# A change to a kernel

A Trainium2 kernel in Tile for eight cores. Each change is traced through the code before it is run; then its result is given, and at the end why.

## The inputs

From the reference program:

~~~python
D_MODEL = 1024
BATCH = 1
SEQ = 1024
DEPTH = 1
GRID_W = 64
CTX_LEN = 256
FOUR_WIDTH = D_MODEL // 2
FOUR_GROUPS = 4
FOUR_GROUP_DIM = FOUR_WIDTH // FOUR_GROUPS
RET_WIDTH = D_MODEL // 2
RET_HEAD_DIM = 64
RET_HEADS = RET_WIDTH // RET_HEAD_DIM
RET_CHUNK = 128
D_FF = 4 * D_MODEL
N_MOD = 6
ROPE_BASE = 10000.0
EPS = 1e-6
IN_SPLITS = (FOUR_WIDTH,
             FOUR_WIDTH + RET_WIDTH,
             FOUR_WIDTH + 2 * RET_WIDTH,
             FOUR_WIDTH + 3 * RET_WIDTH,
             FOUR_WIDTH + 4 * RET_WIDTH,
             FOUR_WIDTH + 4 * RET_WIDTH + D_MODEL)
IN_COLS = FOUR_WIDTH + 4 * RET_WIDTH + 2 * D_MODEL
K_OFF = IN_SPLITS[1]
V_OFF = IN_SPLITS[2]
kernel_name = 'hybrid_fourier_retention_dit_block'
_drawn_inputs = setup_float32
def setup_float32(seed: int = 0) -> dict:
    key = jax.random.key(0)
    ks = jax.random.split(key, 18)
    f32 = jnp.float32
    def nrm(k, shape, s):
        return jax.random.normal(k, shape, f32) * s
    logit0 = jnp.log(2.0 ** (5.0 + jnp.arange(RET_HEADS, dtype=f32)) - 1.0)
    return {
        'x': nrm(ks[0], (BATCH, SEQ, D_MODEL), 1.0),
        'c': nrm(ks[1], (BATCH, D_MODEL), 1.0),
        'ctx': nrm(ks[2], (BATCH, CTX_LEN, D_MODEL), 1.0),
        'c_ctx': nrm(ks[3], (D_MODEL,), 1.0),
        'w_ada': nrm(ks[4], (DEPTH, D_MODEL, N_MOD * D_MODEL), 0.5 * D_MODEL ** -0.5),
        'b_ada': nrm(ks[5], (DEPTH, N_MOD * D_MODEL), 0.01),
        'norm1_gain': 1.0 + nrm(ks[6], (DEPTH, D_MODEL), 0.02),
        'w_in': nrm(ks[7], (DEPTH, D_MODEL, IN_COLS), D_MODEL ** -0.5),
        'four_w_out': nrm(ks[8], (DEPTH, FOUR_WIDTH, D_MODEL), FOUR_WIDTH ** -0.5),
        'ret_decay_logit': logit0[None, None, :] + nrm(ks[9], (DEPTH, 2, RET_HEADS), 0.1),
        'ret_gn_gain': 1.0 + nrm(ks[10], (DEPTH, RET_WIDTH), 0.02),
        'ret_w_out': nrm(ks[11], (DEPTH, RET_WIDTH, D_MODEL), RET_WIDTH ** -0.5),
        'w_out': nrm(ks[12], (DEPTH, D_MODEL, D_MODEL), D_MODEL ** -0.5),
        'norm2_gain': 1.0 + nrm(ks[13], (DEPTH, D_MODEL), 0.02),
        'w_mlp1': nrm(ks[14], (DEPTH, D_MODEL, D_FF), D_MODEL ** -0.5),
        'w_mlp2': nrm(ks[15], (DEPTH, D_FF, D_MODEL), D_FF ** -0.5),
        'final_gain': 1.0 + nrm(ks[16], (D_MODEL,), 0.02),
    }
def setup_float32(seed=0):
    import zlib
    import numpy as np
    out = dict(_drawn_inputs(seed))
    spreads = {}
    factors = {'b_ada': 3.456,
     'norm1_gain': 8.0,
     'ret_gn_gain': 8.0,
     'norm2_gain': 17.366,
     'final_gain': 8.21}
    for name, (base, spread) in spreads.items():
        noise = np.random.default_rng([zlib.crc32(name.encode()), seed]).standard_normal(out[name].shape)
        drawn = base * np.exp(spread * noise) if base else spread * noise
        out[name] = jnp.asarray(drawn.astype(out[name].dtype))
    for name, factor in factors.items():
        out[name] = (out[name] * factor).astype(out[name].dtype)
    return out
def setup_inputs():
    return {k: jnp.asarray(v).astype(jnp.bfloat16) for k, v in setup_float32(0).items()}
~~~

## The kernel

This version passes the check below. Parts that the changes do not touch are left out, as marked.

~~~python
import numpy as np
import ml_dtypes
import concourse.bass as bass
from concourse import mybir
BF = mybir.dt.bfloat16
F32 = mybir.dt.float32
I32 = mybir.dt.int32
A = mybir.AluOpType
F = mybir.ActivationFunctionType
AX = mybir.AxisListType
GROUPS = [list(range(8))]
EPS = 1e-6
SEQ, D, FF = 1024, 1024, 512
HALVES = [(0, 64), (64, 64)]
PIECES = [(0, 0, 64), (1, 0, 32), (1, 32, 32)]
def input_shard_spec():
    ax = ("core_a", "core_b", "hbm")
    return {
        "ret_decay_logit": (None, None, ax),
        "ret_gn_gain": (None, ax),
        "w_mlp1": (None, None, ax),
        "w_mlp2": (None, ax, None),
    }
def _tables():
    p = np.arange(128, dtype=np.float64)
    ident = np.eye(128)
# ... lines 27 to 32 left out
    small = np.concatenate([ident, neg.reshape(128, 8), np.full((128, 2), -128.0),
                            ndiff.reshape(128, 256), mask.reshape(128, 256)], 1)
# ... lines 35 to 55 left out
def kernel(tc, ins, outs):
    nc = tc.nc
    V, S, P, T = nc.vector, nc.scalar, nc.gpsimd, nc.tensor
    out = outs[0]
    t_small, t_rope, t_cs, t_dft = _tables()
    c_small = nc.inline_tensor(t_small, name="c_small")
    c_rope = nc.inline_tensor(t_rope, name="c_rope")
    c_cs = nc.inline_tensor(t_cs, name="c_cs")
    c_dft = nc.inline_tensor(t_dft, name="c_dft")
    def mm(o, l, r, start=True, stop=True):
        return T.matmul(o, l, r, start=start, stop=stop)
    def after(a, b):
        tc.add_manual_dep(a.ins, b.ins.name, mybir.DependencyInfo(mybir.DependencyClass.Sync, mybir.DependencyReason.DATA), reason="order")
    with (
        tc.sbuf_pool(name="sb", bufs=1) as sb,
        tc.sbuf_pool(name="wk", bufs=2) as wk,
        tc.psum_pool(name="pb", bufs=6) as pb,
        tc.psum_pool(name="psm", bufs=2) as psm,
        tc.manual_schedule(engines={mybir.EngineType.PE, mybir.EngineType.Activation, mybir.EngineType.DVE}),
    ):
        def ps(shape, dt=F32):
            return pb.tile(shape, dt, name="pb", tag="pb")
        def ps_sm(shape, dt=F32):
            return psm.tile(shape, dt, name="sm", tag="sm")
        pid = nc.sync.partition_id()
        small = sb.tile([128, 650], BF, name="small")
        cin = sb.tile([128, 2, 8], BF, name="cin")
        xown = sb.tile([128, D], BF, name="xown")
        cown = sb.tile([32, D], BF, name="cown")
        wa1 = wk.tile([128, 8, 256], BF, name="wa1", tag="hid")
        wag = sb.tile([128, 8, 128], BF, name="wag", tag="r2e")
        wa2 = wk.tile([128, 8, 384], BF, name="wa2", tag="part")
        ba1 = sb.tile([128, 2], BF, name="ba1")
        bag = sb.tile([128, 1], BF, name="bag")
        ba2 = sb.tile([128, 3], BF, name="ba2")
        gain1 = sb.tile([128, 8], BF, name="gain1")
        gain2 = sb.tile([128, 8], BF, name="gain2")
        lgt = sb.tile([128, 2], BF, name="lgt")
        gng = sb.tile([128, 64], BF, name="gng")
        fgain = sb.tile([64, D], BF, name="fgain")
        wu = wk.tile([128, 8, 128], BF, name="wu", tag="ob")
        cst = sb.tile([128, 128], BF, name="cst")
        wq = sb.tile([128, 8, 256], BF, name="wq")
        wcs = sb.tile([128, 8, 128], BF, name="wcs")
        wgate = wk.tile([128, 8, 256], BF, name="wgate", tag="hid")
        rope = sb.tile([128, 3, 8, 32], BF, name="rope")
        dft = wk.tile([128, 2, 2, 4, 256], BF, name="dft", tag="part")
        w4 = sb.tile([128, 4, D], BF, name="w4")
        wr = sb.tile([128, 4, D], BF, name="wr")
        wo = sb.tile([128, 8, D], BF, name="wo")
        w1 = sb.tile([128, 8, FF], BF, name="w1")
        w2 = sb.tile([128, 4, D], BF, name="w2")
        x2d = ins["x"][0]
        w_ada = ins["w_ada"][0].rearrange("(p k) n -> p k n", k=8)
        w_in = ins["w_in"][0].rearrange("(k p) n -> p k n", p=128)
        b_ada = ins["b_ada"][0]
        Y = nc.sync
        def slow(eng, o, i):
            return eng.dma_start(out=o, in_=i, allow_slow_non_contiguous=True)
        S.dma_start(out=cin[:, 0, :], in_=ins["c"][0].rearrange("(p k) -> p k", k=8))
        S.dma_start(out=cin[:, 1, :], in_=ins["c_ctx"][:].rearrange("(p k) -> p k", k=8))
        slow(S, lgt[:], ins["ret_decay_logit"][0, :, 0].partition_broadcast(128))
        S.dma_start(out=small[:], in_=c_small[:])
        slow(S, gain1[:], ins["norm1_gain"][0].rearrange("(k p) -> p k", p=128))
        Y.dma_start(out=xown[:], in_=x2d[bass.ds(pid * 128, 128), :])
        Y.dma_start(out=cown[:], in_=ins["ctx"][0, bass.ds(pid * 32, 32), :])
        Y.dma_start(out=wa1[:], in_=w_ada[:, :, bass.ds(pid * 256, 256)])
        slow(Y, ba1[:], b_ada[bass.ds(pid * 256, 256)].rearrange("(b p) -> p b", p=128))
        for j in range(4):
            Y.dma_start(out=wq[:, :, j * 64:(j + 1) * 64], in_=w_in[:, :, bass.ds(512 + 512 * j + pid * 64, 64)])
        late = []
        def load(o, i):
            late.append(slow(Y, o, i))
        load(wu[:], w_in[:, :, bass.ds((pid // 2) * 128, 128)])
        load(cst[:], c_cs[bass.ds(pid, 1)].rearrange("o p f -> (o p) f"))
        load(rope[:], c_rope[:].rearrange("p (a t f) -> p a t f", a=3, t=8))
        load(gng[:], ins["ret_gn_gain"][0].partition_broadcast(128))
        load(wgate[:], w_in[:, :, bass.ds(2560 + pid * 256, 256)])
        dv = c_dft[:].rearrange("p i c (s m) -> p i c s m", s=4)
        for i in range(2):
            load(dft[:, i], dv[:, i])
        w4v = ins["four_w_out"][0].rearrange("(q a) n -> q a n", a=4)
        wrv = ins["ret_w_out"][0].rearrange("(q a) n -> q a n", a=4)
        for i in range(2):
            load(w4[:, 2 * i:2 * i + 2], w4v[:, 2 * i:2 * i + 2])
        for i in range(2):
            load(wr[:, 2 * i:2 * i + 2], wrv[:, 2 * i:2 * i + 2])
        load(wag[:], w_ada[:, :, bass.ds(2048 + pid * 128, 128)])
        load(bag[:], b_ada[bass.ds(2048 + pid * 128, 128)].rearrange("(b p) -> p b", p=128))
        wov = ins["w_out"][0].rearrange("(k p) n -> p k n", p=128)
        for h in range(4):
            load(wo[:, 2 * h:2 * h + 2, :], wov[:, 2 * h:2 * h + 2, :])
        for h in range(2):
            load(wa2[:, 4 * h:4 * h + 4, :], w_ada[:, 4 * h:4 * h + 4, bass.ds(3072 + pid * 384, 384)])
        load(ba2[:], b_ada[bass.ds(3072 + pid * 384, 384)].rearrange("(b p) -> p b", p=128))
        load(gain2[:], ins["norm2_gain"][0].rearrange("(k p) -> p k", p=128))
        w1v = ins["w_mlp1"][0].rearrange("(k p) n -> p k n", p=128)
        w2v = ins["w_mlp2"][0].rearrange("(k p) n -> p k n", p=128)
        for h in range(2):
            load(w1[:, 4 * h:4 * h + 4, :], w1v[:, 4 * h:4 * h + 4, :])
        for h in range(2):
            load(w2[:, 2 * h:2 * h + 2, :], w2v[:, 2 * h:2 * h + 2, :])
        load(fgain[:], ins["final_gain"][:].partition_broadcast(64))
        ident = small[:, 0:128]
        neg = small[:, 128:136].rearrange("p (a b) -> p a b", a=2)
        neg128 = small[:, 136:138]
        ndiff = small[:, 138:394].rearrange("p (a b) -> p a b", a=2)
        mask = small[:, 394:650].rearrange("p (a b) -> p a b", a=2)
        ones = sb.tile([128, 128], BF, name="ones")
        V.memset(ones[:], 1.0)
        mhalf = sb.tile([128, 8], F32, name="mhalf")
        V.memset(mhalf[:], -0.5)
        wz = sb.tile([128, 512], BF, name="wz")
        V.memset(wz[:], 0.0)
        wjunk = sb.tile([128, 1], F32, name="wjunk")
        def rsqrt(o, v, shape, nm):
            a = wk.tile(shape, F32, name=nm + "_a")
            V.tensor_scalar(out=o.bitcast(I32), in0=v.bitcast(I32), scalar1=-0.5, scalar2=float(0x5F3759DF), op0=A.mult, op1=A.add)
            for _ in range(2):
                V.scalar_tensor_tensor(out=a[:], in0=o, scalar=-0.5, in1=o, op0=A.mult, op1=A.mult)
                V.tensor_tensor(out=a[:], in0=a[:], in1=v, op=A.mult)
                V.scalar_tensor_tensor(out=o, in0=a[:], scalar=1.5, in1=o, op0=A.add, op1=A.mult)
        mg = sb.tile([128, 8, 4], F32, name="mg")
        xg = sb.tile([128, 4, 8, 2, 128], BF, name="xg", tag="big0")
        cg = sb.tile([128, 8, 8, 32], BF, name="cg", tag="r4a")
        ga = sb.tile([128, 8, 2, 128], BF, name="ga")
        fg = sb.tile([128, 4, 128], BF, name="fg")
        zg = sb.tile([128, 4, 128], BF, name="zg")
        mgg = sb.tile([128, 8, 1], F32, name="mgg")
        A2 = "R (a p) S f -> S (R p) a f"
        shared = [mg[:], xg[:], cg[:], ga[:], fg[:], zg[:], mgg[:]]
        with tc.collective(replica_groups=GROUPS, shared_outs=shared, sems=10) as cc:
            sems = list(cc.sems)
            def send(dst, src, **kw):
                s = sems.pop()
                inc = cc.remote_dma_broadcast_einops(dst, src, remote_sem=s, **kw)
                cc.wait_inc(s, inc, acquire=[dst])
            def warm(n):
                wp = ps_sm([128, 512])
                for _ in range(n):
                    mm(wp[:], ones[:], wz[:])
            ec = sb.tile([128, 2, 8], F32, name="ec")
            cs = sb.tile([128, 8, 2], BF, name="cs")
            sp = sb.tile([128, 2], F32, name="sp")
            e0 = sb.tile([128, 2], F32, name="e0")
            ssq = sb.tile([128, 2], F32, name="ssq")
            rr = sb.tile([128, 2], F32, name="rr")
            S.activation(wjunk[:], mhalf[:, 0:1], F.Exp)
            warm(11)
            S.activation(ec[:], cin[:], F.Exp, scale=-1.0)
            V.tensor_scalar(out=ec[:], in0=ec[:], scalar1=1.0, scalar2=None, op0=A.add)
            V.reciprocal(out=ec[:], in_=ec[:])
            V.tensor_tensor(out=cs[:].rearrange("p k c -> p c k"), in0=ec[:], in1=cin[:], op=A.mult)
            S.activation(e0[:], lgt[:], F.Abs)
            S.activation(e0[:], e0[:], F.Exp, scale=-1.0)
            V.tensor_scalar(out=sp[:], in0=lgt[:], scalar1=-1.0, scalar2=0.0, op0=A.mult, op1=A.max)
            sq_own = wk.tile([128, D], BF, name="sq_own", tag="junk")
            S.activation(sq_own[:], xown[:], F.Square, accum_out=ssq[:, 0:1])
            V.tensor_scalar(out=ssq[:, 0:1], in0=ssq[:, 0:1], scalar1=1.0 / D, scalar2=EPS, op0=A.mult, op1=A.add)
            P.tensor_tensor(out=rr[:, 0:1], in0=ssq[:, 0:1], in1=mhalf[:, 0:1], op=A.pow)
            xs = sb.tile([128, D], BF, name="xs", tag="r2d")
            V.tensor_scalar(out=xs[:], in0=xown[:], scalar1=rr[:, 0:1], scalar2=None, op0=A.mult)
            S.activation(e0[:], e0[:], F.Ln, bias=1.0)
            xsT = sb.tile([128, 8, 128], BF, name="xsT")
            txs = ps([128, 8, 128], BF)
            for k in range(8):
                T.transpose(txs[:, k, :], xs[:, k * 128:(k + 1) * 128], ident)
            S.copy(xsT[:, 0:4], txs[:, 0:4])
            sq_ctx = wk.tile([32, D], BF, name="sq_ctx", tag="junk")
            V.tensor_copy(xsT[:, 4:8], txs[:, 4:8])
            gate_ = V.tensor_tensor(out=sp[:], in0=sp[:], in1=e0[:], op=A.add)
            for dma in late:
                after(dma, gate_)
            pay = sb.tile([128, 4], F32, name="pay")
            mp1 = ps_sm([128, 2, 2])
            for b in range(2):
                for k in range(8):
                    mm(mp1[:, b, :], wa1[:, k, b * 128:(b + 1) * 128], cs[:, k, :], k == 0, k == 7)
            V.tensor_tensor(out=pay[:].rearrange("p (b c) -> p b c", c=2), in0=mp1[:],
                            in1=ba1[:].unsqueeze(2).broadcast_to([128, 2, 2]), op=A.add)
            for i in range(4):
                send(xg[:, i], xsT[:, 2 * i:2 * i + 2, :], repeat="R p k f -> S p R k f")
                if i == 0:
                    send(mg[:], pay[:], repeat="R p f -> S p R f")
            V.scalar_tensor_tensor(out=sq_ctx[:], in0=cown[:], scalar=1.0, in1=cown[:], op0=A.mult, op1=A.mult, accum_out=ssq[0:32, 1:2])
            V.tensor_scalar(out=ssq[0:32, 1:2], in0=ssq[0:32, 1:2], scalar1=1.0 / D, scalar2=EPS, op0=A.mult, op1=A.add)
            P.tensor_tensor(out=rr[0:32, 1:2], in0=ssq[0:32, 1:2], in1=mhalf[0:32, 0:1], op=A.pow)
            cxs = sb.tile([32, D], BF, name="cxs", tag="r2f")
            V.tensor_scalar(out=cxs[:], in0=cown[:], scalar1=rr[0:32, 1:2], scalar2=None, op0=A.mult)
            cxT = sb.tile([128, 8, 32], BF, name="cxT")
            tcx = ps([128, 8, 32], BF)
            for k in range(8):
                T.transpose(tcx[:, k, :], cxs[:, k * 128:(k + 1) * 128], ident[0:32, 0:32])
            V.tensor_copy(cxT[:], tcx[:])
            send(cg[:], cxT[:], repeat="R p k f -> S p R k f")
            warm(8)
            dec = sb.tile([128, 2, 4], F32, name="dec")
            cd = sb.tile([128, 1], F32, name="cd")
            dexp = sb.tile([128, 2, 128], F32, name="dexp")
            for v in range(2):
                S.activation(dec[:, v, :], neg[:, v, :], F.Exp, scale=sp[:, v:v + 1])
                S.activation(dexp[:, v, :], ndiff[:, v, :], F.Exp, scale=sp[:, v:v + 1])
                h = slice(64 * v, 64 * v + 64)
                S.activation(cd[h, :], neg128[h, 0:1], F.Exp, scale=sp[h, v:v + 1])
            S.activation(wjunk[:], mhalf[:, 0:1], F.Sigmoid)
            P.tensor_tensor(out=dexp[:], in0=dexp[:], in1=mask, op=A.mult)
            dmat = sb.tile([128, 128], F32, name="dmat")
            P.tensor_tensor(out=dmat[:], in0=dexp[:, 0, :], in1=dexp[:, 1, :], op=A.add)
            g1m = sb.tile([128, 2, 8], F32, name="g1m")
# ... lines 265 to 268 left out
            qdec = sb.tile([128, 2], F32, name="qdec")
            V.tensor_scalar(out=qdec[:], in0=dec[:, :, 0], scalar1=0.125, scalar2=None, op0=A.mult)
            def sh(k, v):
                return mg[:, k // 2, (k % 2) * 2 + v:(k % 2) * 2 + v + 1]
            def hT(k, t):
                return xg[:, k // 2, t, k % 2, :]
            hcT = sb.tile([128, 8, 256], BF, name="hcT", tag="r4b")
            qa = sb.tile([128, 8, 256], BF, name="qa", tag="r4d")
            za = sb.tile([128, 8, 128], BF, name="za")
            for k in range(8):
                xk = xg[:, k // 2, :, k % 2, :]
                V.tensor_scalar(out=xk, in0=xk, scalar1=g1m[:, 0, k:k + 1], scalar2=sh(k, 0), op0=A.mult, op1=A.add)
            pas = [ps([128, 2, 256]) for _ in range(4)]
            for k in range(8):
                for t in range(8):
                    m = mm(pas[t // 2][:, t % 2, :], hT(k, t), wq[:, k, :], k == 0 and t % 2 == 0, k == 7 and t % 2 == 1)
            for k in range(8):
                o, i = hcT[:, k, :].rearrange("p (r f) -> p r f", r=8), cg[:, :, k, :]
                if k < 2:
                    S.activation(o, i, F.Identity, scale=g1m[:, 1, k:k + 1], bias=sh(k, 1))
                else:
                    (P if k < 5 else V).tensor_scalar(out=o, in0=i, scalar1=g1m[:, 1, k:k + 1], scalar2=sh(k, 1), op0=A.mult, op1=A.add)
            for j in range(4):
                if j % 2 == 0:
                    S.copy(qa[:, 2 * j:2 * j + 2, :], pas[j][:])
                else:
                    V.tensor_copy(qa[:, 2 * j:2 * j + 2, :], pas[j][:])
            kvc = sb.tile([128, 2, 64], BF, name="kvc")
            kcfb = sb.tile([128, 2, 2, 64], BF, name="kcfb")
            pcs = ps_sm([128, 2, 128])
            for t in range(2):
                for k in (0, 1, 5, 6, 7, 2, 3, 4):
                    mm(pcs[:, t, :], hcT[:, k, t * 128:(t + 1) * 128], wq[:, k, 64:192], k == 0, k == 4)
            wut = wk.tile([128, 8, 128], BF, name="wut", tag="ob")
            wut_ps = ps([128, 8, 128], BF)
            for k in range(8):
                T.transpose(wut_ps[:, k, :], wu[:, k, :], ident)
            S.copy(wut[:], wut_ps[:])
            sga = sb.tile([128, 8, 2, 128], BF, name="sga", tag="r4e")
            def gates(c, j):
                pg_ = ps([128, 4, 128])
                for k in range(8):
                    mm(pg_[:], wgate[:, k, j * 128:(j + 1) * 128], xg[:, k // 2, 4 * c:4 * c + 4, k % 2, :], k == 0, k == 7)
                S.activation(sga[:, 4 * c:4 * c + 4, j, :], pg_[:], F.Sigmoid)
            qkr = sb.tile([128, 8, 2, 2, 32], BF, name="qkr")
            kfb = sb.tile([128, 8, 2, 64], BF, name="kfb", tag="r2a")
            qfb = sb.tile([128, 8, 2, 64], BF, name="qfb", tag="r2b")
            gg = sb.tile([128, 8, 64], BF, name="gg")
            sg = sb.tile([128, 8, 64], BF, name="sg")
            def rotary(h):
# ... lines 319 to 321 left out
                rp = wk.tile([128, 4, 2, 2, 32], BF, name="rp")
                V.tensor_tensor(out=rp[:].rearrange("p t a h f -> p t (a h) f"), in0=src.rearrange("p t (x f) -> p t x f", x=4),
                                in1=rope[:, 0, ts, :].unsqueeze(2).broadcast_to([128, 4, 4, 32]), op=A.mult)
                ru = wk.tile([128, 4, 2, 2, 32], BF, name="ru")
# ... lines 326 to 328 left out
                for v in range(2):
                    V.tensor_scalar(out=kfb[:, ts, v, :], in0=qkr[:, ts, 1].rearrange("p t h f -> p t (h f)"), scalar1=dec[:, v, 1:2], scalar2=None, op0=A.mult)
            def qdecay(h):
                ts = slice(h * 4, h * 4 + 4)
                for v in range(2):
                    S.activation(qfb[:, ts, v, :], qkr[:, ts, 0].rearrange("p t h f -> p t (h f)"), F.Copy, scale=qdec[:, v:v + 1])
            kv_ps = ps_sm([128, 8, 64])
            def kvs(h):
                for t in range(h * 4, h * 4 + 4):
                    mm(kv_ps[:, t, :], kfb[:, t].rearrange("p v f -> p (v f)"), qa[:, t, 128:192])
            qkT = sb.tile([128, 2, 2, 2, 128], BF, name="qkT", tag="r4c")
            qfbT = sb.tile([128, 8, 128], BF, name="qfbT")
            am = sb.tile([128, 8, 128], BF, name="am")
            def qk_T(h):
                tq = ps([128, 2, 2, 128], BF)
                for i in range(2):
                    for e in range(2):
                        for a in range(2):
                            T.transpose(tq[64 * e:64 * e + 64, i, a, :], qkr[:, 4 * h + 2 * i + e, a].rearrange("p h f -> p (h f)"), ident)
                S.copy(qkT[:, h], tq[:])
            def qfb_T(h):
                tq = ps([128, 4, 128], BF)
                for t in range(4):
                    T.transpose(tq[:, t, :], qfb[:, 4 * h + t].rearrange("p v f -> p (v f)"), ident)
                S.copy(qfbT[:, 4 * h:4 * h + 4], tq[:])
            def scores(h):
                scs = [ps([128, 2, 128]) for _ in range(2)]
                for i in range(2):
                    for e in range(2):
                        sl = slice(64 * e, 64 * e + 64)
                        mm(scs[e][:, i, :], qkT[sl, h, i, 1, :], qkT[sl, h, i, 0, :])
                return scs
            def decay_scores(h, scs):
                for e in range(2):
                    V.tensor_tensor(out=am[:, 4 * h:4 * h + 4, :].rearrange("p (i e) f -> p e i f", e=2)[:, e], in0=scs[e][:],
                                    in1=dmat[:].unsqueeze(1).broadcast_to([128, 2, 128]), op=A.mult)
# ... lines 365 to 394 left out
            st = sb.tile([128, 8, 64], F32, name="st")
            stb = sb.tile([128, 8, 64], BF, name="stb")
# ... lines 397 to 415 left out
            osq = sb.tile([128, 8, 64], BF, name="osq")
            S.activation(osq[:], o_ps[:], F.Square)
            gates(1, 0)
            def z(j):
                return za[:, 2 * j:2 * j + 2, :]
            fa = sb.tile([128, 4, 2, 128], BF, name="fa", tag="r2c")
            fs = sb.tile([128, 4, 2, 128], BF, name="fs", tag="r2f")
            for i, (j0, j1, op) in enumerate([(0, 2, A.add), (0, 2, A.subtract), (1, 3, A.add), (1, 3, A.subtract)]):
                P.tensor_tensor(out=fa[:, i], in0=z(j0), in1=z(j1), op=op)
            oss = sb.tile([128, 8], F32, name="oss")
            orr = sb.tile([128, 8], F32, name="orr")
            zt = sb.tile([128, 8, 64], BF, name="zt")
            zz = sb.tile([128, 8, 64], BF, name="zz")
# ... lines 429 to 434 left out
            zT = sb.tile([64, 1024], BF, name="zT")
# ... lines 436 to 448 left out
            fT = sb.tile([64, 1024], BF, name="fT")
# ... lines 450 to 463 left out
            payg = sb.tile([128, 1], F32, name="payg")
# ... lines 465 to 470 left out
        xoT = sb.tile([128, 8, 128], BF, name="xoT", tag="r2d")
# ... lines 472 to 475 left out
        ya = sb.tile([128, 8, 128], BF, name="ya", tag="r2a")
        yb = sb.tile([128, 8, 128], BF, name="yb", tag="r2b")
        yy = sb.tile([128, 8, 128], BF, name="yy", tag="r2c")
# ... lines 479 to 489 left out
        mg2 = sb.tile([128, 8, 3], F32, name="mg2")
        mgf = mg2[:].rearrange("p r b -> p (r b)")
        sh2, sc2, g2c = (mgf[:, 8 * i:8 * i + 8] for i in range(3))
        hg = [sb.tile([128, 8, 8, r], BF, name=f"hg{i}", tag=f"hg{i}" if r == 64 else "r4" + " ab"[i]) for i, (_, _, r) in enumerate(PIECES)]
        pg = [sb.tile([128, 8, 8, r], BF, name=f"pg{i}", tag=f"pg{i}" if r == 64 else "r4" + " cd"[i]) for i, (_, _, r) in enumerate(PIECES)]
        og = sb.tile([128, 8, D], BF, name="og", tag="big0")
        NP = len(PIECES)
        with tc.collective(replica_groups=GROUPS, shared_outs=[og[:], mg2[:]] + [t[:] for t in hg + pg], sems=4 * NP + 1) as cc:
            sems = list(cc.sems)
            def send(dst, src, **kw):
                s = sems.pop()
                inc = cc.remote_dma_broadcast_einops(dst, src, remote_sem=s, **kw)
                cc.wait_inc(s, inc, acquire=[dst])
            x1 = sb.tile([128, 8, 128], F32, name="x1", tag="r4e")
            for c, (o, r) in enumerate(HALVES):
                y2 = ps([128, 8, r])
                for d in range(8):
                    for k in range(8):
                        mm(y2[:, d, :], wo[:, k, d * 128:(d + 1) * 128], yy[:, k, o:o + r], k == 0, k == 7)
                x1c = x1[:, :, o:o + r]
                V.tensor_tensor(out=x1c, in0=y2[:], in1=g1c.unsqueeze(2).broadcast_to([128, 8, r]), op=A.mult)
                V.tensor_tensor(out=x1c, in0=x1c, in1=xoT[:, :, o:o + r], op=A.add)
                sq = wk.tile([128, 8, r], BF, name="sq")
                S.activation(sq[:], x1c, F.Square)
                ss = ps_sm([128, r])
                for k in range(8):
                    mm(ss[:], ones[:], sq[:, k, :], k == 0, k == 7)
                vv = wk.tile([128, r], F32, name="vv")
                r2 = wk.tile([128, r], F32, name="r2")
                V.tensor_scalar(out=vv[:], in0=ss[:], scalar1=1.0 / D, scalar2=EPS, op0=A.mult, op1=A.add)
                rsqrt(r2[:], vv[:], [128, r], "rn2")
                for i, (ci, po, pr) in enumerate(PIECES):
                    if ci != c:
                        continue
                    h2 = sb.tile([128, 8, pr], BF, name=f"h2_{i}")
                    V.tensor_tensor(out=h2[:], in0=x1[:, :, o + po:o + po + pr], in1=r2[:, po:po + pr].unsqueeze(1).broadcast_to([128, 8, pr]), op=A.mult)
                    send(hg[i][:], h2[:], repeat="R p k f -> S p R k f")
            pay2 = sb.tile([128, 3], F32, name="pay2")
            mp2 = ps_sm([128, 3])
            for b in range(3):
                for k in range(8):
                    mm(mp2[:, b:b + 1], wa2[:, k, b * 128:(b + 1) * 128], cs[:, k, 0:1], k == 0, k == 7)
            V.tensor_tensor(out=pay2[:], in0=mp2[:], in1=ba2[:], op=A.add)
            send(mg2[:], pay2[:], repeat="R p f -> S p R f")
            G2 = sb.tile([128, 8], F32, name="G2")
            V.scalar_tensor_tensor(out=G2[:], in0=sc2, scalar=1.0, in1=gain2[:], op0=A.add, op1=A.mult)
            sh2b = sb.tile([128, 8], BF, name="sh2b")
            V.tensor_copy(sh2b[:], sh2)
            b1_ps = ps_sm([128, 4])
            for f in range(4):
                for k in range(8):
                    mm(b1_ps[:, f:f + 1], w1[:, k, f * 128:(f + 1) * 128], sh2b[:, k:k + 1], k == 0, k == 7)
            for k in range(8):
                V.tensor_scalar(out=w1[:, k, :], in0=w1[:, k, :], scalar1=G2[:, k:k + 1], scalar2=None, op0=A.mult)
            b1 = sb.tile([128, 4], F32, name="b1")
            V.tensor_copy(b1[:], b1_ps[:])
            def mlp(i):
                r = PIECES[i][2]
                R = 8 * r
                hid = wk.tile([128, 4, 8, r], BF, name="hid", tag="hid")
                for f in range(4):
                    p1 = ps([128, 8, r])
                    for k in range(8):
                        mm(p1[:], w1[:, k, f * 128:(f + 1) * 128], hg[i][:, :, k, :], k == 0, k == 7)
                    hr = wk.tile([128, 8, r], BF, name="hr")
                    S.activation(hr[:], p1[:], F.Relu, bias=b1[:, f:f + 1])
                    V.tensor_tensor(out=hid[:, f], in0=hr[:], in1=hr[:], op=A.mult)
                part = wk.tile([128, 2, 8, 4, r], BF, name="part", tag="part")
                for d in range(8):
                    p2 = ps([128, 8, r])
                    for f in range(4):
                        mm(p2[:], w2[:, f, d * 128:(d + 1) * 128], hid[:, f], f == 0, f == 3)
                    if d % 2 == 0:
                        S.copy(part[:, d // 4, :, d % 4, :], p2[:])
                    else:
                        V.tensor_copy(part[:, d // 4, :, d % 4, :], p2[:])
                    if d % 4 == 3:
                        send(pg[i][:, :, d - 3:d + 1, :], part[:, d // 4], rearrange="R P S D F -> S P R D F")
            def tail(i):
                c, po, r = PIECES[i]
                o = HALVES[c][0] + po
                sm = ps([128, 8, r])
                for R_ in range(8):
                    mm(sm[:], ident, pg[i][:, R_], R_ == 0, R_ == 7)
                x2 = wk.tile([128, 8, r], F32, name="x2", tag="junk")
                x2b = wk.tile([128, 8, r], BF, name="x2b")
                V.tensor_tensor(out=x2[:], in0=sm[:], in1=g2c.unsqueeze(2).broadcast_to([128, 8, r]), op=A.mult)
                V.tensor_tensor(out=x2b[:], in0=x2[:], in1=x1[:, :, o:o + r], op=A.add)
                sq2 = wk.tile([128, 8, r], BF, name="sq2", tag="sq")
                S.activation(sq2[:], x2b[:], F.Square)
                s2 = ps_sm([r, 1])
                for k in range(8):
                    mm(s2[:], sq2[:, k, :], ones[:, 0:1], k == 0, k == 7)
                v2 = wk.tile([r, 1], F32, name="v2")
                rf = wk.tile([r, 1], F32, name="rf")
                V.tensor_scalar(out=v2[:], in0=s2[:], scalar1=1.0 / D, scalar2=EPS, op0=A.mult, op1=A.add)
                P.tensor_tensor(out=rf[:], in0=v2[:], in1=mhalf[0:r, 0:1], op=A.pow)
                to = ps([r, 8, 128], BF)
                for k in range(8):
                    T.transpose(to[:, k, :], x2b[:, k, :], ident)
                ob = wk.tile([r, D], BF, name="ob", tag="ob")
                V.scalar_tensor_tensor(out=ob[:], in0=to[:].rearrange("p k f -> p (k f)"), scalar=rf[:], in1=fgain[0:r, :], op0=A.mult, op1=A.mult)
                send(og[o:o + r], ob[:], repeat="R p f -> S p R f")
                Y.dma_start(out=out[0].rearrange("(s p) f -> p s f", p=128)[o:o + r], in_=og[o:o + r])
            for i in range(NP):
                mlp(i)
                if i > 0:
                    tail(i - 1)
            tail(NP - 1)
~~~

## The check

Each version is built for the chip and then run in the instruction-level simulator with its race detector on. The run must end, and the outputs must be finite and agree with the reference within bounds. A version can fail by a data race, a semaphore race, a deadlock, NaN or inf, wrong values, a read of memory that it has not written, or a refusal by the build. The simulator fills memory that was never written with NaN and refuses most reads of bytes that still belong to an earlier tile. Tile gives a tile its slot at its first write; tiles of one tag take their slots in the order in which the code first writes them, while other ready work may be reordered; a deadlock over slots is found when the kernel is built.

## Change 1, to the kernel above

~~~diff
--- before.py
+++ after.py
@@ -71,7 +71,7 @@
         tc.sbuf_pool(name="wk", bufs=2) as wk,
         tc.psum_pool(name="pb", bufs=6) as pb,
         tc.psum_pool(name="psm", bufs=2) as psm,
-        tc.manual_schedule(engines={mybir.EngineType.PE, mybir.EngineType.Activation, mybir.EngineType.DVE}),
+        tc.manual_schedule(engines={mybir.EngineType.PE, mybir.EngineType.Activation, mybir.EngineType.DVE, mybir.EngineType.Pool}),
     ):
         def ps(shape, dt=F32):
             return pb.tile(shape, dt, name="pb", tag="pb")
@@ -92,7 +92,7 @@
         gain2 = sb.tile([128, 8], BF, name="gain2")
         lgt = sb.tile([128, 2], BF, name="lgt")
         gng = sb.tile([128, 64], BF, name="gng")
-        fgain = sb.tile([64, D], BF, name="fgain")
+        fgain = sb.tile([128, 8], BF, name="fgain")
         wu = wk.tile([128, 8, 128], BF, name="wu", tag="ob")
         cst = sb.tile([128, 128], BF, name="cst")
         wq = sb.tile([128, 8, 256], BF, name="wq")
@@ -115,14 +115,14 @@
         S.dma_start(out=cin[:, 0, :], in_=ins["c"][0].rearrange("(p k) -> p k", k=8))
         S.dma_start(out=cin[:, 1, :], in_=ins["c_ctx"][:].rearrange("(p k) -> p k", k=8))
         slow(S, lgt[:], ins["ret_decay_logit"][0, :, 0].partition_broadcast(128))
-        S.dma_start(out=small[:], in_=c_small[:])
-        slow(S, gain1[:], ins["norm1_gain"][0].rearrange("(k p) -> p k", p=128))
+        Y.dma_start(out=small[:], in_=c_small[:])
         Y.dma_start(out=xown[:], in_=x2d[bass.ds(pid * 128, 128), :])
         Y.dma_start(out=cown[:], in_=ins["ctx"][0, bass.ds(pid * 32, 32), :])
         Y.dma_start(out=wa1[:], in_=w_ada[:, :, bass.ds(pid * 256, 256)])
         slow(Y, ba1[:], b_ada[bass.ds(pid * 256, 256)].rearrange("(b p) -> p b", p=128))
         for j in range(4):
             Y.dma_start(out=wq[:, :, j * 64:(j + 1) * 64], in_=w_in[:, :, bass.ds(512 + 512 * j + pid * 64, 64)])
+        slow(Y, gain1[:], ins["norm1_gain"][0].rearrange("(k p) -> p k", p=128))
         late = []
         def load(o, i):
             late.append(slow(Y, o, i))
@@ -155,7 +155,7 @@
             load(w1[:, 4 * h:4 * h + 4, :], w1v[:, 4 * h:4 * h + 4, :])
         for h in range(2):
             load(w2[:, 2 * h:2 * h + 2, :], w2v[:, 2 * h:2 * h + 2, :])
-        load(fgain[:], ins["final_gain"][:].partition_broadcast(64))
+        load(fgain[:], ins["final_gain"][:].rearrange("(k p) -> p k", p=128))
         ident = small[:, 0:128]
         neg = small[:, 128:136].rearrange("p (a b) -> p a b", a=2)
         neg128 = small[:, 136:138]
@@ -175,6 +175,10 @@
                 V.scalar_tensor_tensor(out=a[:], in0=o, scalar=-0.5, in1=o, op0=A.mult, op1=A.mult)
                 V.tensor_tensor(out=a[:], in0=a[:], in1=v, op=A.mult)
                 V.scalar_tensor_tensor(out=o, in0=a[:], scalar=1.5, in1=o, op0=A.add, op1=A.mult)
+        def warm(n):
+            wp = ps_sm([128, 512])
+            for _ in range(n):
+                mm(wp[:], ones[:], wz[:])
         mg = sb.tile([128, 8, 4], F32, name="mg")
         xg = sb.tile([128, 4, 8, 2, 128], BF, name="xg", tag="big0")
         cg = sb.tile([128, 8, 8, 32], BF, name="cg", tag="r4a")
@@ -190,10 +194,6 @@
                 s = sems.pop()
                 inc = cc.remote_dma_broadcast_einops(dst, src, remote_sem=s, **kw)
                 cc.wait_inc(s, inc, acquire=[dst])
-            def warm(n):
-                wp = ps_sm([128, 512])
-                for _ in range(n):
-                    mm(wp[:], ones[:], wz[:])
             ec = sb.tile([128, 2, 8], F32, name="ec")
             cs = sb.tile([128, 8, 2], BF, name="cs")
             sp = sb.tile([128, 2], F32, name="sp")
@@ -203,14 +203,14 @@
             S.activation(wjunk[:], mhalf[:, 0:1], F.Exp)
             warm(11)
             S.activation(ec[:], cin[:], F.Exp, scale=-1.0)
+            S.activation(e0[:], lgt[:], F.Abs)
+            S.activation(e0[:], e0[:], F.Exp, scale=-1.0)
+            sq_own = wk.tile([128, D], BF, name="sq_own", tag="ob")
+            S.activation(sq_own[:], xown[:], F.Square, accum_out=ssq[:, 0:1])
             V.tensor_scalar(out=ec[:], in0=ec[:], scalar1=1.0, scalar2=None, op0=A.add)
             V.reciprocal(out=ec[:], in_=ec[:])
             V.tensor_tensor(out=cs[:].rearrange("p k c -> p c k"), in0=ec[:], in1=cin[:], op=A.mult)
-            S.activation(e0[:], lgt[:], F.Abs)
-            S.activation(e0[:], e0[:], F.Exp, scale=-1.0)
             V.tensor_scalar(out=sp[:], in0=lgt[:], scalar1=-1.0, scalar2=0.0, op0=A.mult, op1=A.max)
-            sq_own = wk.tile([128, D], BF, name="sq_own", tag="junk")
-            S.activation(sq_own[:], xown[:], F.Square, accum_out=ssq[:, 0:1])
             V.tensor_scalar(out=ssq[:, 0:1], in0=ssq[:, 0:1], scalar1=1.0 / D, scalar2=EPS, op0=A.mult, op1=A.add)
             P.tensor_tensor(out=rr[:, 0:1], in0=ssq[:, 0:1], in1=mhalf[:, 0:1], op=A.pow)
             xs = sb.tile([128, D], BF, name="xs", tag="r2d")
@@ -221,11 +221,8 @@
             for k in range(8):
                 T.transpose(txs[:, k, :], xs[:, k * 128:(k + 1) * 128], ident)
             S.copy(xsT[:, 0:4], txs[:, 0:4])
-            sq_ctx = wk.tile([32, D], BF, name="sq_ctx", tag="junk")
-            V.tensor_copy(xsT[:, 4:8], txs[:, 4:8])
-            gate_ = V.tensor_tensor(out=sp[:], in0=sp[:], in1=e0[:], op=A.add)
-            for dma in late:
-                after(dma, gate_)
+            sq_ctx = wk.tile([32, D], BF, name="sq_ctx", tag="ob")
+            V.scalar_tensor_tensor(out=sq_ctx[:], in0=cown[:], scalar=1.0, in1=cown[:], op0=A.mult, op1=A.mult, accum_out=ssq[0:32, 1:2])
             pay = sb.tile([128, 4], F32, name="pay")
             mp1 = ps_sm([128, 2, 2])
             for b in range(2):
@@ -233,20 +230,23 @@
                     mm(mp1[:, b, :], wa1[:, k, b * 128:(b + 1) * 128], cs[:, k, :], k == 0, k == 7)
             V.tensor_tensor(out=pay[:].rearrange("p (b c) -> p b c", c=2), in0=mp1[:],
                             in1=ba1[:].unsqueeze(2).broadcast_to([128, 2, 2]), op=A.add)
+            V.tensor_copy(xsT[:, 4:8], txs[:, 4:8])
+            V.tensor_scalar(out=ssq[0:32, 1:2], in0=ssq[0:32, 1:2], scalar1=1.0 / D, scalar2=EPS, op0=A.mult, op1=A.add)
+            V.tensor_tensor(out=sp[:], in0=sp[:], in1=e0[:], op=A.add)
+            send(mg[:], pay[:], repeat="R p f -> S p R f")
             for i in range(4):
                 send(xg[:, i], xsT[:, 2 * i:2 * i + 2, :], repeat="R p k f -> S p R k f")
-                if i == 0:
-                    send(mg[:], pay[:], repeat="R p f -> S p R f")
-            V.scalar_tensor_tensor(out=sq_ctx[:], in0=cown[:], scalar=1.0, in1=cown[:], op0=A.mult, op1=A.mult, accum_out=ssq[0:32, 1:2])
-            V.tensor_scalar(out=ssq[0:32, 1:2], in0=ssq[0:32, 1:2], scalar1=1.0 / D, scalar2=EPS, op0=A.mult, op1=A.add)
             P.tensor_tensor(out=rr[0:32, 1:2], in0=ssq[0:32, 1:2], in1=mhalf[0:32, 0:1], op=A.pow)
             cxs = sb.tile([32, D], BF, name="cxs", tag="r2f")
             V.tensor_scalar(out=cxs[:], in0=cown[:], scalar1=rr[0:32, 1:2], scalar2=None, op0=A.mult)
+            warm(6)
             cxT = sb.tile([128, 8, 32], BF, name="cxT")
             tcx = ps([128, 8, 32], BF)
             for k in range(8):
                 T.transpose(tcx[:, k, :], cxs[:, k * 128:(k + 1) * 128], ident[0:32, 0:32])
-            V.tensor_copy(cxT[:], tcx[:])
+            gate_ = V.tensor_copy(cxT[:], tcx[:])
+            for dma in late:
+                after(dma, gate_)
             send(cg[:], cxT[:], repeat="R p k f -> S p R k f")
             warm(8)
             dec = sb.tile([128, 2, 4], F32, name="dec")
@@ -282,17 +282,17 @@
             for k in range(8):
                 for t in range(8):
                     m = mm(pas[t // 2][:, t % 2, :], hT(k, t), wq[:, k, :], k == 0 and t % 2 == 0, k == 7 and t % 2 == 1)
+            for j in range(4):
+                if j % 2 == 0:
+                    S.copy(qa[:, 2 * j:2 * j + 2, :], pas[j][:])
+                else:
+                    V.tensor_copy(qa[:, 2 * j:2 * j + 2, :], pas[j][:])
             for k in range(8):
                 o, i = hcT[:, k, :].rearrange("p (r f) -> p r f", r=8), cg[:, :, k, :]
                 if k < 2:
                     S.activation(o, i, F.Identity, scale=g1m[:, 1, k:k + 1], bias=sh(k, 1))
                 else:
                     (P if k < 5 else V).tensor_scalar(out=o, in0=i, scalar1=g1m[:, 1, k:k + 1], scalar2=sh(k, 1), op0=A.mult, op1=A.add)
-            for j in range(4):
-                if j % 2 == 0:
-                    S.copy(qa[:, 2 * j:2 * j + 2, :], pas[j][:])
-                else:
-                    V.tensor_copy(qa[:, 2 * j:2 * j + 2, :], pas[j][:])
             kvc = sb.tile([128, 2, 64], BF, name="kvc")
             kcfb = sb.tile([128, 2, 2, 64], BF, name="kcfb")
             pcs = ps_sm([128, 2, 128])
@@ -501,6 +501,7 @@
                 inc = cc.remote_dma_broadcast_einops(dst, src, remote_sem=s, **kw)
                 cc.wait_inc(s, inc, acquire=[dst])
             x1 = sb.tile([128, 8, 128], F32, name="x1", tag="r4e")
+            x1b = sb.tile([128, 2, 8, 128], BF, name="x1b", tag="x1b")
             for c, (o, r) in enumerate(HALVES):
                 y2 = ps([128, 8, r])
                 for d in range(8):
@@ -524,6 +525,9 @@
                     h2 = sb.tile([128, 8, pr], BF, name=f"h2_{i}")
                     V.tensor_tensor(out=h2[:], in0=x1[:, :, o + po:o + po + pr], in1=r2[:, po:po + pr].unsqueeze(1).broadcast_to([128, 8, pr]), op=A.mult)
                     send(hg[i][:], h2[:], repeat="R p k f -> S p R k f")
+            P.tensor_copy(x1b[:, 0], x1[:])
+            P.tensor_tensor(out=x1b[:, 1], in0=x1[:], in1=x1b[:, 0], op=A.subtract)
+            warm(6)
             pay2 = sb.tile([128, 3], F32, name="pay2")
             mp2 = ps_sm([128, 3])
             for b in range(3):
@@ -543,10 +547,10 @@
                 V.tensor_scalar(out=w1[:, k, :], in0=w1[:, k, :], scalar1=G2[:, k:k + 1], scalar2=None, op0=A.mult)
             b1 = sb.tile([128, 4], F32, name="b1")
             V.tensor_copy(b1[:], b1_ps[:])
-            def mlp(i):
+            hids, parts = {}, {}
+            def mlp1(i):
                 r = PIECES[i][2]
-                R = 8 * r
-                hid = wk.tile([128, 4, 8, r], BF, name="hid", tag="hid")
+                hid = hids[i] = wk.tile([128, 4, 8, r], BF, name="hid", tag="hid")
                 for f in range(4):
                     p1 = ps([128, 8, r])
                     for k in range(8):
@@ -554,29 +558,39 @@
                     hr = wk.tile([128, 8, r], BF, name="hr")
                     S.activation(hr[:], p1[:], F.Relu, bias=b1[:, f:f + 1])
                     V.tensor_tensor(out=hid[:, f], in0=hr[:], in1=hr[:], op=A.mult)
-                part = wk.tile([128, 2, 8, 4, r], BF, name="part", tag="part")
-                for d in range(8):
+            def mlp2(i, half):
+                r = PIECES[i][2]
+                hid = hids[i]
+                if half == 0:
+                    parts[i] = wk.tile([128, 2, 8, 4, r], BF, name="part", tag="part")
+                part = parts[i]
+                for d in range(4 * half, 4 * half + 4):
                     p2 = ps([128, 8, r])
                     for f in range(4):
                         mm(p2[:], w2[:, f, d * 128:(d + 1) * 128], hid[:, f], f == 0, f == 3)
                     if d % 2 == 0:
-                        S.copy(part[:, d // 4, :, d % 4, :], p2[:])
+                        S.activation(part[:, half, :, d % 4, :], p2[:], F.Copy, scale=g2c[:, d:d + 1])
                     else:
-                        V.tensor_copy(part[:, d // 4, :, d % 4, :], p2[:])
-                    if d % 4 == 3:
-                        send(pg[i][:, :, d - 3:d + 1, :], part[:, d // 4], rearrange="R P S D F -> S P R D F")
-            def tail(i):
+                        V.tensor_scalar(out=part[:, half, :, d % 4, :], in0=p2[:], scalar1=g2c[:, d:d + 1], scalar2=None, op0=A.mult)
+                send(pg[i][:, :, 4 * half:4 * half + 4, :], part[:, half], rearrange="R P S D F -> S P R D F")
+            def tail_sum(i):
                 c, po, r = PIECES[i]
                 o = HALVES[c][0] + po
                 sm = ps([128, 8, r])
-                for R_ in range(8):
-                    mm(sm[:], ident, pg[i][:, R_], R_ == 0, R_ == 7)
-                x2 = wk.tile([128, 8, r], F32, name="x2", tag="junk")
+                for h in range(2):
+                    hs = slice(4 * h, 4 * h + 4)
+                    for n in range(2):
+                        mm(sm[:, hs], ident, x1b[:, n, hs, o:o + r], n == 0, False)
+                    for R_ in range(8):
+                        mm(sm[:, hs], ident, pg[i][:, R_, hs], False, R_ == 7)
                 x2b = wk.tile([128, 8, r], BF, name="x2b")
-                V.tensor_tensor(out=x2[:], in0=sm[:], in1=g2c.unsqueeze(2).broadcast_to([128, 8, r]), op=A.mult)
-                V.tensor_tensor(out=x2b[:], in0=x2[:], in1=x1[:, :, o:o + r], op=A.add)
                 sq2 = wk.tile([128, 8, r], BF, name="sq2", tag="sq")
-                S.activation(sq2[:], x2b[:], F.Square)
+                S.activation(sq2[:], sm[:], F.Square)
+                V.tensor_tensor(out=x2b[:], in0=sm[:], in1=fgain[:].unsqueeze(2).broadcast_to([128, 8, r]), op=A.mult)
+                return sq2, x2b
+            def tail_out(i, sq2, x2b):
+                c, po, r = PIECES[i]
+                o = HALVES[c][0] + po
                 s2 = ps_sm([r, 1])
                 for k in range(8):
                     mm(s2[:], sq2[:, k, :], ones[:, 0:1], k == 0, k == 7)
@@ -587,12 +601,17 @@
                 to = ps([r, 8, 128], BF)
                 for k in range(8):
                     T.transpose(to[:, k, :], x2b[:, k, :], ident)
-                ob = wk.tile([r, D], BF, name="ob", tag="ob")
-                V.scalar_tensor_tensor(out=ob[:], in0=to[:].rearrange("p k f -> p (k f)"), scalar=rf[:], in1=fgain[0:r, :], op0=A.mult, op1=A.mult)
-                send(og[o:o + r], ob[:], repeat="R p f -> S p R f")
+                ob = wk.tile([r, 8, 128], BF, name="ob", tag="ob")
+                S.activation(ob[:, 0:4], to[:, 0:4], F.Copy, scale=rf[:])
+                V.tensor_scalar(out=ob[:, 4:8], in0=to[:, 4:8], scalar1=rf[:], scalar2=None, op0=A.mult)
+                send(og[o:o + r], ob[:].rearrange("p k f -> p (k f)"), repeat="R p f -> S p R f")
                 Y.dma_start(out=out[0].rearrange("(s p) f -> p s f", p=128)[o:o + r], in_=og[o:o + r])
             for i in range(NP):
-                mlp(i)
+                mlp1(i)
                 if i > 0:
-                    tail(i - 1)
-            tail(NP - 1)
+                    t = tail_sum(i - 1)
+                mlp2(i, 0)
+                if i > 0:
+                    tail_out(i - 1, *t)
+                mlp2(i, 1)
+            tail_out(NP - 1, *tail_sum(NP - 1))
~~~

### Trace

1. The diff in order.
 - Pool joins `manual_schedule`.
 - `fgain` goes from [64, 1024] to [128, 8], and its load from a broadcast to `(k p) -> p k`.
 - `small` and `gain1` loads move to the `Y` queue, and `warm` moves before the first collective.
 - The Exp/Abs/Square activations on S move up. `sq_own` and `sq_ctx` change tag from "junk" to "ob".
 - The `sq_ctx` square moves before `pay`; `sp += e0` and the `xsT[:, 4:8]` copy move after it. `send(mg)` goes first.
 - `gate_` becomes the copy into `cxT`, and `warm(6)` is added.
 - The `qa` copies move before the `hcT` loop.
 - New `x1b` [128, 2, 8, 128] BF, two Pool writes and another `warm(6)`.
 - `mlp` and `tail` are split. `g2c` is applied in the `part` copies, x1 is added through PSUM, and `fgain` is applied before the transpose.

2. Space. Added: `x1b`, 2*8*128*2 = 4096 bytes per partition. Removed: tag "junk", two slots of 2048 (`sq_own` 1024*2, `x2` 8*64*4), which is 4096, and about 2032 from `fgain`. Tag "ob" keeps its maximum of 2048 (`wu` 8*128*2). The total shrinks.

3. Semaphores. In the first collective the visible sends remain `mg`, four of `xg` and `cg`: six, as before, from a budget of 10; the rest is left out and unchanged. In the second: `hg` 3, `mg2` 1, `pg` 3*2 = 6, `og` 3, total 13 = `4 * NP + 1`. `sems.pop()` never runs dry.

4. Early arithmetic. Is `e0` still Abs, Exp, Ln in that order? Yes: Abs and Exp precede `sq_own`, and `S.activation(e0[:], e0[:], F.Ln, bias=1.0)` follows. `sp` is added to `e0` before `dec` reads `sp`. `ssq[0:32, 1:2]` is written by `accum_out`, then scaled, then read by the Pool pow. Each name has its writer ahead of its reader.

5. `gain1` now loads on `Y` before the `late` list and is not gated; its reader in the partly omitted `g1m` lines gets its wait from Tile. `small` is likewise tracked.

6. Tag "ob", pool `wk`, `bufs=2`. The first writes in code order are: `load(wu[:], ...)`, then `S.activation(sq_own[:], xown[:], F.Square, ...)`, then `V.scalar_tensor_tensor(out=sq_ctx[:], ...)`, then `S.copy(wut[:], ...)`, then the three `ob`. Before the change the first two were `wu` and `wut`, since the squares sat in "junk". Now `wu` is first, `sq_own` second, `sq_ctx` third. Tiles of one tag take their slots in that order, so `sq_own` may not be first-written until the `wu` DMA has been placed.

7. What does the `wu` DMA wait for? It is the first element of `late`, and `for dma in late: after(dma, gate_)` adds a Sync edge that puts it behind `gate_`. `gate_` is now `V.tensor_copy(cxT[:], tcx[:])`. Backwards: `tcx` comes from transposes of `cxs`; `cxs` is `cown` scaled by `rr[0:32, 1:2]`; `rr` is the pow of `ssq[0:32, 1:2]`; that `ssq` is the `accum_out` of the instruction which first writes `sq_ctx`.

8. Can `sq_ctx` be written before `wu`? By the tag order, no: `wu`, then `sq_own`, then `sq_ctx`. So the `wu` DMA waits for `gate_`, `gate_` waits for the `sq_ctx` square, and that square's slot comes after `wu`'s turn. That is a cycle. Even with the `sq_own` slot free, the third tile may not pass the first.

9. Would `sq_own` alone close a cycle? It also must follow `wu`. In manual order on S, `S.copy(xsT[:, 0:4])` and everything after it stand behind the `sq_own` square; `xs` needs `rr[:, 0:1]` from it. So DVE and PE stall there as well, and DVE reaches `gate_` in its fixed order only afterwards. This is a second closed path through the same tag.

10. Was the old code free of this? There `gate_` was `sp += e0`, behind `sq_own` and `sq_ctx`'s program position, but those tiles took "junk", whose first writers are not late DMAs. No tile of "ob" was written before `gate_` except `wu`, so no cycle. The change altered both halves: the tag, and a gate that depends on the tile in it.

11. Other late tiles in shared tags: `wgate` follows `wa1` in "hid", and `wa1` is not late; `dft` then `wa2` in "part" have no earlier tile; `wag` is the first user of "r2e" in the printed lines. None closes another cycle with `gate_`.

12. PSUM in `tail_sum`. `sm` at r = 64 is 8*64*4 = 2048 bytes, one bank. For h = 0, n = 0 starts; n = 1 and eight `pg` matmuls accumulate. For h = 1, n = 0 starts again and clears bits of the whole bank. Does that lose h = 0? The Trainium skill's PSUM page says `first_mm` clears bits and not data, and h = 0's group is already finished when h = 1 begins in PE order. The sums stand.

13. Values. `part` column d times `g2c[:, d:d + 1]`, summed over ranks, equals the old sum times `g2c`. `x1b[:, 0] + x1b[:, 1]` carries x1 as high part plus remainder. `sq2` reads `sm` before the gain, and `x2b` applies `fgain` as (k p), matching feature k*128 + p; `rf` scales rows later. The algebra agrees.

14. Operands. The new Pool instructions touch `x1` and `x1b`, both SBUF, so Pool's lack of PSUM access is not met. `sm` is read by S and V only. `mlp1(2)` takes the "hid" slot of piece 0, released after `mlp2(0, 1)`, which precedes it on PE. The `hcT` writes and `qa` copies use disjoint tiles, and `pas` is released earlier.

15. Weighing. Semaphores, space, PSUM groups and arithmetic close. The "ob" cycle of steps 6 to 9 does not: `wu` waits on `gate_`, `gate_` on `sq_ctx`, and `sq_ctx` on `wu`'s turn in the tag. It holds on every schedule that keeps the tag's write order and is met while slots are allocated. The forecast is a deadlock found at build time.

Verdict before the run: it deadlocks (chance of passing: 8 in 100).

### Result

The version deadlocked.

~~~text
concourse.bass_interp.DeadlockException: Deadlock detected!
Core 0, ins I-150, InstDMACopy from kernel.py::114 deadlocked waiting for instruction I-291, InstTensorCopy from kernel.py::247 to complete in instruction I-150
Core 0, ins I-151, InstDMACopy from kernel.py::114 deadlocked waiting for instruction I-291, InstTensorCopy from kernel.py::247 to complete in instruction I-151
Core 0, ins I-151, InstDMACopy from kernel.py::114 deadlocked waiting for instruction I-150, InstDMACopy from kernel.py::114 to start in instruction I-151
Core 0, ins I-154, InstDMACopy from kernel.py::114 deadlocked waiting for instruction I-151, InstDMACopy from kernel.py::114 to start in instruction I-154
Core 0, ins I-157, InstDMACopy from kernel.py::114 deadlocked waiting for instruction I-291, InstTensorCopy from 
~~~

## Trying a fix

Step 8 found this fault. I-150, the first late DMA of line 114 and likely the load of `wu`, waits for I-291, the `gate_` copy into `cxT`. That copy follows the squares, which stand behind `wu` in "ob". I-151 queues behind I-150. The message is cut.

~~~diff
--- before.py
+++ after.py
@@ -206,5 +206,5 @@
             S.activation(e0[:], lgt[:], F.Abs)
             S.activation(e0[:], e0[:], F.Exp, scale=-1.0)
-            sq_own = wk.tile([128, D], BF, name="sq_own", tag="ob")
+            sq_own = sb.tile([128, D], BF, name="sq_own", tag="r2a")
             S.activation(sq_own[:], xown[:], F.Square, accum_out=ssq[:, 0:1])
             V.tensor_scalar(out=ec[:], in0=ec[:], scalar1=1.0, scalar2=None, op0=A.add)
@@ -222,5 +222,5 @@
                 T.transpose(txs[:, k, :], xs[:, k * 128:(k + 1) * 128], ident)
             S.copy(xsT[:, 0:4], txs[:, 0:4])
-            sq_ctx = wk.tile([32, D], BF, name="sq_ctx", tag="ob")
+            sq_ctx = sb.tile([32, D], BF, name="sq_ctx", tag="r2b")
             V.scalar_tensor_tensor(out=sq_ctx[:], in0=cown[:], scalar=1.0, in1=cown[:], op0=A.mult, op1=A.mult, accum_out=ssq[0:32, 1:2])
             pay = sb.tile([128, 4], F32, name="pay")
~~~

Both squares leave the tag of the gated `wu`. Their new slots, "r2a" and "r2b", already hold 2048 bytes per partition for `kfb` and `qfb`, first written well after `gate_`, so the space total stays. "ob" returns to `wu`, `wut`, `ob`. The remaining risk is a second fault that the stop hid, such as an order that Pool's manual schedule fixes in the left-out lines, or the split tail. Chance of passing: 80 in 100.

The patched version passed the check.

The run confirms that taking both squares out of "ob" cures the fault for the check, and it showed no second fault; the patched version was not run on a chip. The two hunks were tested only together, so neither is proven alone. The change gives up only its reuse of "ob" for the squares. In the printed lines `kfb` and `qfb` come after them in any case. That I-150 is the load of `wu` remains a likely reading.

## Why change 1 failed

The deciding rule stands with the check: tiles of one tag are first written in code order. A free second slot in "ob" therefore does not let a square pass `wu`. Before the change the load of `wu` also waited for `gate_`, but the squares were in "junk", whose tiles no late load writes, so neither square waited for `wu`.

On a chip. The build stops while the instructions are being ordered, so no program exists and nothing reaches a chip.

The trace in hindsight. The forecast was right, and by the real cause. Steps 6 to 8 decided it, and step 9's second path through `sq_own` is real too; the patched version has neither.

Step 10 is false in "No tile of "ob" was written before `gate_` except `wu`": none was, since `after(dma, gate_)` held the `wu` load behind the old `gate_` as well. Where the same step speaks of `sq_ctx`'s position, only its `wk.tile` line stood ahead of the old `gate_`; the square that first writes `sq_ctx` came after it. The step's last sentence misleads too: the old `gate_` already stood behind the `sq_own` square, through the scaling of `ssq[:, 0:1]` ahead of it on DVE and the `Ln` of `e0` behind the square on S. Moving `sq_own` to "ob" alone would therefore have closed a cycle with the old gate.

The counts hold on recount: 4096 bytes for `x1b`, 13 semaphores, 2048 bytes for `sm`.

Steps 3, 5 and 11 rest partly on left-out lines. The patched version, which keeps the rest of the change, settles their doubts and those of steps 12 to 14 for the simulator only.

To carry over. When a scratch tile moves to another pool tag, or a gate on delayed loads moves later, list the tag's first writes in code order and check that no earlier tile's first write waits on an instruction that needs a later tile of that tag, or that stands behind that tile's first write in an engine's fixed order.
